# A change to a kernel

A Trainium2 kernel in raw Bass. Each change is traced through the code before it is run; then its result is given, and at the end why.

## The inputs

From the reference program:

~~~python
D_MODEL = 1024
BATCH = 1
SEQ = 512
DEPTH = 1
D_MIX = D_MODEL
D_A = D_MIX // 2
D_B = D_MIX - D_A
N_HEADS_A = 8
HEAD_DIM_A = D_A // N_HEADS_A
N_GROUPS_B = 8
GROUP_DIM_B = D_B // N_GROUPS_B
CHUNK = 128
CONV_WIDTH = 31
D_IN = 2 * D_A + 2 * D_B
D_FF = -(-8 * D_MODEL // (3 * 256)) * 256
N_MOD = 6
EPS = 1e-6
DEPTH_2 = 2
HEAD_DIM = 64
FOX_HEADS = 8
NSA_HEADS = 8
NSA_KV_GROUPS = 2
NSA_GROUP_SIZE = NSA_HEADS // NSA_KV_GROUPS
CMP_BLOCK = 32
CMP_STRIDE = 16
SLC_BLOCK = 64
N_SELECT = 16
WINDOW = 512
Q_BLOCK = 128
POOL_WINDOWS = (2, 4, 8, 16)
POOL_GROUP = D_MODEL // len(POOL_WINDOWS)
FFN_HIDDEN = -(-8 * D_MODEL // (3 * 256)) * 256
RMS_EPS = 1e-6
NEG_INF = -1e30
BIG = 1e30
N_EVEN = (DEPTH_2 + 1) // 2
N_ODD = DEPTH_2 // 2
MIX_WIDTH = (FOX_HEADS + NSA_HEADS) * HEAD_DIM
KV_DIM = NSA_KV_GROUPS * HEAD_DIM
IN_COLS = sum(IN_SIZES)
_drawn_inputs = setup_inputs
def setup_inputs(seed=0):
    out = dict(first_inputs(seed))
    for name, value in second_inputs(seed + 1).items():
        if name != "x":
            out[name + "_2"] = value
    return out
def setup_inputs(seed=0):
    import zlib
    import numpy as np
    out = dict(_drawn_inputs(seed))
    spreads = {}
    factors = {'b_in': 4.644, 'a_ln_g': 4.483, 'a_ln_b': 8.0, 'b_conv_b': 4.27, 'b_gn_b': 6.684}
    for name, (base, spread) in spreads.items():
        noise = np.random.default_rng([zlib.crc32(name.encode()), seed]).standard_normal(out[name].shape)
        drawn = base * np.exp(spread * noise) if base else spread * noise
        out[name] = __import__('jax').numpy.asarray(drawn.astype(out[name].dtype))
    for name, factor in factors.items():
        out[name] = (out[name] * factor).astype(out[name].dtype)
    return out
~~~

## The kernel

This version passes the check below. Parts that the changes do not touch are left out, as marked.

~~~python
from contextlib import ExitStack
import numpy as np
import concourse.bass as bass
from concourse import mybir
F32 = mybir.dt.float32
F32R = mybir.dt.float32r
ALU = mybir.AluOpType
ACT = mybir.ActivationFunctionType
P = 128
S = 512
D = 1024
C = D // P
TC = S // P
DA = D // 2
CA = DA // P
# ... lines 16 to 19 left out
CF = FF // P
KH = CF // 2
NH = 8
# ... lines 23 to 36 left out
NVEC = _at
ADA_N = 8
ADA_A = 2 * C
ADA_B = (ADA_N - 4) * C
ADA_C = 2 * C
PER = ADA_B // 16
R_P1 = ADA_A // 4
G = {"w_out": 2, "ffi0": 11, "ffo0": 4, "att5": 2, "att6": 4, "att_out": 2, "ffi1": 11, "ffo1": 4,
     "pool": 1, "ffi2": 11, "ffo2": 4}
ROUND, N0, O0 = {}, {}, {}
LAG = 3
_r, _b, _o = R_P1 + 4, 16, 2 + 16
for _n in ("w_out", "ffi0", "ffo0", "att5", "att6", "att_out", "ffi1", "ffo1", "pool", "ffi2", "ffo2"):
    ROUND[_n], N0[_n], O0[_n] = _r, _b, _o
    _r += G[_n]
    _b += 0 if _n == "pool" else 4 * G[_n]
    _o += 8 if _n == "pool" else (2 if _n.startswith("ffo") else 4) * G[_n]
def build_program(nc, xT, vec, ada_w, w_in, w_out, ffi, ffo, ln_rows, ws, bs, att_w, att_out, bf, pe, w1, w2,
                  pool_w, f2i, f2o, outT):
    ctx = ExitStack()
    with ctx:
        def sb(name, shape, dt=F32):
# ... lines 59 to 96 stand in the diff
            U = lb("u_act", [P, CA, S])
            V = lb("v_act", [P, CA, S])
            Y = lb("y_pad", [P, CA, S + TAPS])
            SIG = lb("sig", [P, S])
            CV = lb("conv", [P, CA, S])
            VT = lb("v_tok", [P, TC, DA])
# ... lines 103 to 109 stand in the diff
            BN = lb("bn", [P, TC, 6])
            MV = lb("mv", [P, TC, 2])
            R32 = lb("r32", [P, 3, 32])
            AAC = lb("ada_acc", [P, 2, D])
            YP = lb("y_shifted", [P, 2, 4, S + 4 * (QUADS - 1)])
            WC = lb("conv_w_tiles", [P, 2, 4 * QUADS, 32])
            D32 = lb("eye32", [P, 32])
            AWB = lb("ada_w", [P, 4, D])
            R8 = SIG[0:GB, :]
        with ExitStack() as life:
            def lb2(name, shape, dt=F32):
                return life.enter_context(nc.sbuf_tensor(name, shape, dt))
            with ExitStack() as sub:
                W1B = sub.enter_context(nc.sbuf_tensor("w1b", [P, 2, CMPB, P], F32))
            AH = lb2("ao_hi", [P, C, S], F32R)
            AL = lb2("ao_lo", [P, C, S], F32R)
            with ExitStack() as sub:
                KE = sub.enter_context(nc.sbuf_tensor("ke", [P, 2, NCMP, CMPB], F32))
            SC = lb2("scores", [P, 4, 2 * S])
            PT = lb2("p_t", [P, 2, 2 * S])
            FQ = [lb2(f"fq{i}", [P, S]) for i in range(2)]
# ... lines 131 to 138 left out
            SELB = lb2("c_selector", [P, NH, P], F32R)
            CR = lb2("c_rows", [P, S], F32R)
            W2B = lb2("w2b", [P, 2, P])
            VCT = lb2("vct", [NCMP, P])
            DM = lb2("dist", [P, S])
            MSK = lb2("mask", [P, S])
            LF = lb2("log_f_sum", [NH, S])
            PEB = lb2("peb", [P, 2, CMPB])
            SI = lb2("sel_small", [P, NH])
            BF = lb2("bf_sb", [NH, 1])
            GT = lb2("g_tok", [P, TC, 3 * NH])
            G0 = lb2("g0", [NCMP, 2, P])
            G1 = lb2("g1", [P, 2, NCMP])
            KCF = lb2("kcf", [P, 2, NCMP])
            DC = lb2("dist_cmp", [P, TC, NCMP])
            CM = lb2("mask_cmp", [P, TC, NCMP])
            ALB = lb2("alibi", [P, 2, S])
            CLB = lb2("alibi_cmp", [P, 2, TC, NCMP])
            SL = lb2("slopes", [P, NH])
            GTS = lb2("g_it", [P, 2, TC, 4])
            AST = lb2("att_stat", [P, 3, 40])
        with ExitStack() as life:
            def lb3(name, shape, dt=F32):
                return life.enter_context(nc.sbuf_tensor(name, shape, dt))
# ... lines 163 to 174 stand in the diff
        raw_used = sem("raw_block_used")
        ld_ada = [sem(f"ada_block_loaded{i}") for i in range(4)]
        ada_used = sem("ada_block_added")
        ld_late = [sem(f"late_ada_loaded{i}") for i in range(2)]
        late_mul, late_used = sem("late_ada_multiplied"), sem("late_ada_added")
        ada_mul = sem("ada_block_multiplied")
        ada_sum = sem("ada_vector_summed")
        ld_x, ld_vec, ld_ln, ld_ws, ld_bs, ld_att = (sem(n) for n in (
            "x_loaded", "vec_loaded", "ln_loaded", "ws_loaded", "bs_loaded", "att_const_loaded"))
        const_ready, pool_chain, c_ready, mod_ready = (sem(n) for n in (
            "const_ready", "pool_chain", "c_ready", "mod_ready"))
        store_done = sem("store_done")
        ld_small = sem("att_vectors_loaded")
        wait_held = sem("wait_held")
        x_ready = sem("x_final")
        n_ms = sem("norm_mean_square")
        n_rs = sem("norm_power")
        n_dg = sem("norm_diagonal")
        n_rb = sem("norm_broadcast")
        n_sq = sem("norm_squares")
        n_used = sem("norm_squares_summed")
# ... lines 196 to 218 left out
        def split_hi(n, par, s, kc, rnd, first=False):
# ... lines 220 to 222 left out
            nc.scalar.activation(WH[par][:, 0:kc * P], RAW[s][:, 0:kc * P], ACT.Copy).then_inc(whi, 1)
        def split_lo(n, par, s, kc):
            nc.vector.wait_ge(whi, n + 1)
            nc.vector.tensor_tensor(WL[par][:, 0:kc * P], RAW[s][:, 0:kc * P],
                                    WH[par][:, 0:kc * P].bitcast(F32), ALU.subtract).then_inc(wlo, 1)
# ... lines 228 to 234 left out
        def follow(name):
            return {"w_out": (C, ROUND["ffi0"]), "ffi0": (KH, ROUND["ffo0"]), "ffo0": (C, ROUND["att5"]),
                    "att5": (C, ROUND["att6"]), "att6": (C, ROUND["att_out"]), "att_out": (C, ROUND["ffi1"]),
                    "ffi1": (KH, ROUND["ffo1"]), "ffo1": None, "ffi2": (KH, ROUND["ffo2"]), "ffo2": None}[name]
        def kc_of(name):
            return KH if name.startswith("ffo") else C
# ... lines 241 to 258 left out
        def block(n, par, kc, hi, lo, k0, bank, start, stop, ready=None, between=None):
            pe_ = nc.tensor
            pe_.wait_ge(wlo, n + 1)
            for k in range(kc):
                if ready is not None:
                    pe_.wait_ge(n_lo, ready + k + 1)
                w_h, w_l = WH[par][:, k * P:(k + 1) * P], WL[par][:, k * P:(k + 1) * P]
                pe_.matmul(bank[:, :], w_h, hi[:, k0 + k, :], start=start and k == 0, stop=False)
                pe_.matmul(bank[:, :], w_h, lo[:, k0 + k, :], start=False, stop=False)
                last = pe_.matmul(bank[:, :], w_l, hi[:, k0 + k, :], start=False, stop=stop and k == kc - 1)
# ... lines 269 to 277 left out
        def pe_phase_renewed(name, q):
            pe_, n = nc.tensor, N0[name]
            def part(t, k):
                w_h, w_l = WH[t][:, k * P:(k + 1) * P], WL[t][:, k * P:(k + 1) * P]
                pe_.matmul(PS[t][:, :], w_h, HH[:, k, :], start=k == 0, stop=False)
                pe_.matmul(PS[t][:, :], w_h, HL[:, k, :], start=False, stop=False)
                return pe_.matmul(PS[t][:, :], w_l, HH[:, k, :], start=False, stop=k == C - 1)
# ... lines 285 to 301 left out
            def later(g, t):
                nc.tensor.wait_ge(ev[t % 2], O0[name] // 2 + 2 * g + t // 2)
                block(N0[name] + 4 * g + t, t % 2, C, HH, HL, 0, PS[t % 2], True, True)
# ... lines 305 to 309 left out
        def pe_down(name, hid_ready):
            with nc.tensor.Fori(0, G[name]) as g:
                for t in range(4):
                    if t % 2 == 0:
                        nc.tensor.wait_ge(ev[t // 2], O0[name] // 2 + g)
                    nc.tensor.wait_ge(hid_ready, KH * (t % 2 + 1))
                    block(N0[name] + 4 * g + t, t % 2, KH, FH, FL, KH * (t % 2), PS[t // 2],
                          t % 2 == 0, t % 2 == 1)
        def pe_sum(nj_):
            nc.tensor.wait_ge(n_acc, nj_.acc_end)
            for i in range(TC):
                m = nc.tensor.matmul(NS[:, i:i + 1], ACC[:, i * P:(i + 1) * P], ONE[:, 0:1], start=True, stop=True)
            m.then_inc(n_used, 1)
        def pe_bcast(nj_, bank=None):
            nc.tensor.wait_ge(n_dg, nj_.turn)
            nc.tensor.matmul((RB if bank is None else bank)[:, :], ONE[:, :], DG, start=True, stop=True).then_inc(n_rb, 1)
        def pe_sum_cross(nj_, js):
            nc.tensor.wait_ge(n_xms, 9 * js + 9)
            nc.tensor.wait_ge(n_mms, 9 * js + 9)
            for a, acc in enumerate((SXM, SMM)):
                for i in range(TC):
                    m = nc.tensor.matmul(NS[:, 4 + 4 * a + i:5 + 4 * a + i], acc[:, i * P:(i + 1) * P], ONE[:, 0:1],
                                         start=True, stop=True)
            m.then_inc(n_used, 1)
        def pe_bcast_next(nj_):
            nc.tensor.wait_ge(n_dg, nj_.turn)
            nc.tensor.matmul(RB2[:, :], ONE[:, :], DG, start=True, stop=True).then_inc(n_rb, 1)
        def dve_mean(nj_, width):
            nc.vector.wait_ge(n_used, nj_.used + 1)
            nc.vector.tensor_scalar(STAT[:, 0:4], NS[:, 0:4], 1.0 / width, EPS, ALU.mult, ALU.add).then_inc(n_ms, 1)
# ... lines 340 to 343 left out
        def diag(nj_, col):
            nc.vector.wait_ge(n_rs, nj_.count)
            nc.vector.tensor_tensor(DG.rearrange("p (i t) -> p i t", i=TC),
                                    IDN[:, :].rearrange("p (i t) -> p i t", i=1).to_broadcast([P, TC, P]),
                                    STAT[:, col:col + 4].rearrange("p (i t) -> p i t", t=1).to_broadcast([P, TC, P]),
                                    ALU.mult).then_inc(n_dg, 1)
        def dve_next_mean(nj_, js):
            v = nc.vector
            v.wait_ge(n_used, nj_.used + 1)
            v.tensor_tensor(STAT[:, 0:4], STAT[:, 4:8], NS[:, 8:12], ALU.mult).then_inc(n_st, 1)
            v.wait_ge(n_st, 4 * js + 1)
            v.scalar_tensor_tensor(STAT[:, 0:4], NS[:, 4:8], 2.0, STAT[:, 0:4], ALU.mult, ALU.add).then_inc(n_st, 1)
            v.wait_ge(n_st, 4 * js + 2)
            v.tensor_tensor(STAT[:, 0:4], STAT[:, 0:4], STAT[:, 4:8], ALU.mult).then_inc(n_st, 1)
            v.wait_ge(n_st, 4 * js + 3)
            v.scalar_tensor_tensor(STAT[:, 8:12], STAT[:, 0:4], 1.0 / D, STAT[:, 8:12], ALU.mult,
                                   ALU.add).then_inc(n_ms, 1)
            v.sem_inc(n_st, 1)
        def pool_rsqrt(nj_):
            nc.gpsimd.wait_ge(n_ms, nj_.count)
            nc.gpsimd.tensor_tensor(STAT[:, 4:8], STAT[:, 0:4], NHALF[:, 0:4], ALU.pow).then_inc(n_rs, 1)
        def pool_rsqrt_next(nj_):
            nc.gpsimd.wait_ge(n_ms, nj_.count)
            nc.gpsimd.tensor_tensor(STAT[:, 12:16], STAT[:, 8:12], NHALF[:, 0:4], ALU.pow).then_inc(n_rs, 1)
        def sq_p1(k):
            return (U if k < CA else V)[:, k % CA, :]
        def sq_m(k):
            return M[:, k, :]
# ... lines 372 to 375 left out
        def pool_sum(nj_, K, sq):
            nc.gpsimd.wait_ge(n_sq, nj_.sq + 1)
            for k in range(1, K):
# ... lines 379 to 381 left out
                nc.gpsimd.tensor_tensor(ACC, sq(k), sq(0) if k == 1 else ACC, ALU.add).then_inc(n_acc, 1)
        def act_parts(nj_, K, k0=0, shift=None):
            for k in range(K):
                nc.scalar.wait_ge(n_t, nj_.t + k + 1)
                if shift is None:
                    nc.scalar.activation(HH[:, k0 + k, :], TMP[:, k % 2, :], ACT.Copy).then_inc(n_hi, 1)
                else:
                    nc.scalar.activation(HH[:, k0 + k, :], TMP[:, k % 2, :], ACT.Identity,
                                         bias=shift(k)).then_inc(n_hi, 1)
        def dve_parts(nj_, K, src, gain, k0=0, shift=None, bank=None, between=None):
            nc.vector.wait_ge(n_rb, nj_.turn)
            def low(k):
                nc.vector.wait_ge(n_hi, nj_.hi + k + 1)
                hi = HH[:, k0 + k, :].bitcast(F32)
                if shift is None:
                    nc.vector.tensor_tensor(HL[:, k0 + k, :], TMP[:, k % 2, :], hi, ALU.subtract).then_inc(n_lo, 1)
                else:
                    nc.vector.scalar_tensor_tensor(HL[:, k0 + k, :], TMP[:, k % 2, :], shift(k), hi, ALU.add,
                                                   ALU.subtract).then_inc(n_lo, 1)
            for k in range(K):
                if k >= 2:
                    nc.vector.wait_ge(n_lo, nj_.lo + k - 1)
                nc.vector.scalar_tensor_tensor(TMP[:, k % 2, :], src(k), gain(k),
                                               (RB if bank is None else bank)[:, :], ALU.mult, ALU.mult).then_inc(n_t, 1)
# ... lines 406 to 410 left out
        def vcol(name, k):
            return VEC[:, COL[name] + k:COL[name] + k + 1]
        def dve_clear_acc(nj_):
            nc.vector.memset(ACC, 0.0).then_inc(n_acc, 1)
        def dve_gated(nj_, name, m, b, gate0):
            cnt = O0[name] // 2
            nc.vector.wait_ge(mm, m[1])
            nc.vector.scalar_tensor_tensor(X[:, bass.ds(m[0], 1), :], PS[b][:, :].rearrange("p (a s) -> p a s", a=1),
                                           MOD[:, bass.ds(gate0 + m[0], 1)], X[:, bass.ds(m[0], 1), :],
# ... lines 420 to 422 left out
            nc.vector.tensor_tensor(ACC, ACC, TMP[:, b, :], ALU.add).then_inc(n_acc, 1)
        def act_gated(nj_, name, m, b, half):
            nc.scalar.wait_ge(ev[b], O0[name] // 2 + half + 1)
            nc.scalar.activation(TMP[:, b:b + 1, :], X[:, bass.ds(m, 1), :], ACT.Square).then_inc(n_sq, 1)
        def act_m(nj_, name, m, b, done, gain, js):
            nc.scalar.wait_ge(mm, done)
            nc.scalar.activation(M[:, bass.ds(m, 1), :], PS[b][:, :].rearrange("p (a s) -> p a s", a=1), ACT.Copy,
                                 scale=gain)
            nc.scalar.wait_ge(n_acc, nj_.acc + m)
            if js is None:
                nc.scalar.activation(TMP[:, b, :], PS[b][:, :], ACT.Square).then_inc(ev[b], 1)
            else:
                nc.scalar.wait_ge(n_mms, 9 * js + m + 1)
                nc.scalar.activation(TMP[:, b, :], PS[b][:, :], ACT.Square)
                nc.scalar.activation(TMM[:, b, :], PS[b][:, :], ACT.Square, scale=gain).then_inc(ev[b], 1)
        def dve_clear_cross(js):
            nc.vector.memset(SXM, 0.0).then_inc(n_xms, 1)
            nc.vector.memset(SMM, 0.0).then_inc(n_mms, 1)
        def dve_cross(m, b, js):
            nc.vector.tensor_tensor(TXM[:, b:b + 1, :], M[:, bass.ds(m, 1), :], X[:, bass.ds(m, 1), :],
                                    ALU.mult).then_inc(n_xm, 1)
            nc.vector.wait_ge(n_mms, 9 * js + m + 1)
            nc.vector.tensor_tensor(SMM, SMM, TMM[:, b, :], ALU.add).then_inc(n_mms, 1)
            nc.vector.wait_ge(n_xm, 8 * js + m + 1)
            nc.vector.wait_ge(n_xms, 9 * js + m + 1)
            nc.vector.tensor_tensor(SXM, SXM, TXM[:, b, :], ALU.add).then_inc(n_xms, 1)
        def dve_m(nj_, name, m, b, half, js):
            nc.vector.wait_ge(ev[b], O0[name] // 2 + half + 1)
            nc.vector.wait_ge(n_acc, nj_.acc + m + 1)
            nc.vector.tensor_tensor(ACC, ACC, TMP[:, b, :], ALU.add).then_inc(n_acc, 1)
            if js is not None:
                dve_cross(m, b, js)
        def dve_add_normed(nj_, xs):
            nc.vector.wait_ge(n_rb, nj_.turn)
            def add(k):
                nc.vector.wait_ge(n_t, nj_.t + k + 1)
                nc.vector.tensor_tensor(X[:, k, :], X[:, k, :], TMP[:, k % 2, :], ALU.add).then_inc(xs, 1)
            for k in range(C):
                if k >= 2:
                    nc.vector.wait_ge(xs, k - 1)
                nc.vector.tensor_tensor(TMP[:, k % 2, :], M[:, k, :], RB[:, :], ALU.mult).then_inc(n_t, 1)
# ... lines 464 to 466 left out
        def dve_renew(r, q, js, xs, gain, use, spread=True, under_power=None, under_broadcast=None):
# ... lines 468 to 474 left out
            for k in range(C):
                if k >= 2:
                    nc.vector.wait_ge(xs, k - 1)
                nc.vector.tensor_tensor(TMP[:, k % 2, :], M[:, k, :], RB[:, :], ALU.mult).then_inc(n_t, 1)
                nc.vector.wait_ge(n_t, r.t + k + 1)
                nc.vector.tensor_tensor(X[:, k, :], X[:, k, :], TMP[:, k % 2, :], ALU.add).then_inc(xs, 1)
# ... lines 481 to 488 left out
        def dve_low(q, xs, gain):
            def use(k):
                nc.vector.wait_ge(n_hi, q.hi + k + 1)
                nc.vector.scalar_tensor_tensor(HL[:, k, :], X[:, k, :], gain(k), HH[:, k, :].bitcast(F32), ALU.mult,
                                               ALU.subtract).then_inc(n_lo, 1)
            return use
        def act_renewed(q, js, xs, gain):
            for k in range(C):
                nc.scalar.wait_ge(xs, k + 1)
                nc.scalar.activation(HH[:, k, :], X[:, k, :], ACT.Copy, scale=gain(k)).then_inc(n_hi, 1)
            nc.scalar.wait_ge(n_rb, q.turn)
            nc.scalar.activation(RQ, RB2[:, :], ACT.Copy).then_inc(rq_ready, 1)
        ff = [{k: sem(f"ffn{j}_{k}") for k in ("silu", "hid", "hid_hi", "hid_lo")} for j in range(3)]
        xs = [sem(f"x_renewed{j}") for j in range(5)]
        def act_ffi(name, s, g, t):
            j, o = 2 * g + t // 2, O0[name] // 2 + 2 * g + t // 2
            if t % 2 == 0:
                nc.scalar.wait_ge(mm, N0[name] + 4 * g + t + 1)
                nc.scalar.activation(TMP[:, t // 2, :], PS[0][:, :], ACT.Silu).then_inc(ev[0], 1)
            else:
                nc.scalar.wait_ge(ev[1], o + 1)
                nc.scalar.activation(FH[:, bass.ds(j, 1), :], TMP2[:, t // 2:t // 2 + 1, :],
                                     ACT.Copy).then_inc(s["hid_hi"], 1)
        def act_ffi_scaled(name, s, g, t):
            j = 2 * g + t // 2
            if t % 2 == 0:
                nc.scalar.wait_ge(ev[0], O0[name] // 2 + j + 1)
                nc.scalar.activation(TMP[:, t // 2, :], TMP[:, t // 2, :], ACT.Silu).then_inc(s["silu"], 1)
            else:
                nc.scalar.wait_ge(s["hid"], j + 1)
                nc.scalar.activation(FH[:, bass.ds(j, 1), :], TMP2[:, t // 2:t // 2 + 1, :],
                                     ACT.Copy).then_inc(s["hid_hi"], 1)
        def dve_ffi_scaled(name, s, g, t, rq):
            j = 2 * g + t // 2
            nc.vector.wait_ge(mm, N0[name] + 4 * g + t + 1)
            if t % 2 == 0:
                nc.vector.wait_ge(rq_ready, rq)
                nc.vector.tensor_tensor(TMP[:, t // 2, :], PS[0][:, :], RQ, ALU.mult).then_inc(ev[0], 1)
            else:
                nc.vector.wait_ge(s["silu"], j + 1)
                nc.vector.wait_ge(wlo, N0[name] + 4 * g + t + 2)
                nc.vector.tensor_tensor(TMP2[:, t // 2, :], TMP[:, t // 2, :], PS[1][:, :],
                                        ALU.mult).then_inc(ev[1], 1)
                nc.vector.wait_ge(ev[1], O0[name] // 2 + j + 1)
                nc.vector.tensor_tensor(TMP2[:, t // 2, :], TMP2[:, t // 2, :], RQ, ALU.mult).then_inc(s["hid"], 1)
                nc.vector.wait_ge(s["hid_hi"], j + 1)
                nc.vector.tensor_tensor(FL[:, bass.ds(j, 1), :], TMP2[:, t // 2:t // 2 + 1, :],
                                        FH[:, bass.ds(j, 1), :].bitcast(F32), ALU.subtract).then_inc(s["hid_lo"], 1)
        def dve_ffi(name, s, g, t):
            j, o = 2 * g + t // 2, O0[name] // 2 + 2 * g + t // 2
            if t % 2 == 1:
# ... lines 540 to 542 left out
                nc.vector.tensor_tensor(TMP2[:, t // 2, :], TMP[:, t // 2, :], PS[1][:, :],
                                        ALU.mult).then_inc(ev[1], 1)
                nc.vector.wait_ge(s["hid_hi"], j + 1)
                nc.vector.tensor_tensor(FL[:, bass.ds(j, 1), :], TMP2[:, t // 2:t // 2 + 1, :],
# ... lines 547 to 563 left out
        blk = ctx.enter_context(nc.Block())
        @blk.sync
        def _(sp):
            sp.dma_start(VEC[:, :], vec).then_inc(ld_vec, 16)
            def load(s, src, width):
                sp.dma_start(RAW[s][:, 0:width], src).then_inc(ld[s], 16)
# ... lines 570 to 573 left out
            sp.dma_start(X[:, :, :], xT).then_inc(ld_x, 16)
# ... lines 575 to 620 left out
            stream("ffo0", ffo, KH * P)
# ... lines 622 to 625 left out
            stream("ffo1", f2o, KH * P)
# ... lines 627 to 633 left out
            stream("ffo2", f2o, KH * P, base=16)
            for k in range(C):
                sp.wait_ge(xs[4], k + 1)
                sp.dma_start(outT[:, k, :], X[:, k, :]).then_inc(store_done, 16)
            sp.wait_ge(store_done, 16 * C)
        @blk.gpsimd
        def _(pool):
# ... lines 641 to 645 left out
            chain(pool.memset(IDN[:, :], 0.0))
            chain(pool.affine_select(out=IDN[:, :], in_=IDN[:, :], compare_op=ALU.not_equal, fill=1.0, base=0,
                                     pattern=[[-1, P]], channel_multiplier=1))
            chain(pool.memset(NHALF[:, :], -0.5))
# ... lines 650 to 661 left out
            chain(pool.tensor_tensor(D32[:, :], IDN[:, 0:32], IDN[:, 32:64], ALU.add))
            for t in (2, 3):
                chain(pool.tensor_tensor(D32[:, :], D32[:, :], IDN[:, 32 * t:32 * t + 32], ALU.add))
            pool.memset(ONE[:, :], 1.0).then_inc(const_ready, 1)
# ... lines 666 to 669 left out
            def conv_tiles(c):
                w = VEC[:, COL["conv_w"] + 32 * c:COL["conv_w"] + 32 * c + 32]
# ... lines 672 to 684 left out
            pool.tensor_tensor(STAT[:, 12:16], STAT[:, 8:12], NHALF[:, :], ALU.pow).then_inc(j1["rsv"], 1)
# ... lines 686 to 690 left out
            chain(pool.memset(LACC, 0.0))
            def late_load(i, src):
                pool.dma_start(LW[:, i % 2, :], src).then_inc(ld_late[i % 2], 16)
            for i in range(2):
                late_load(i, ada_w[ADA_A + ADA_B + i])
            for i in range(ADA_C):
                w, acc = LW[:, i % 2, :], LACC[:, i // C, :]
                pool.wait_ge(ld_late[i % 2], 16 * (i // 2 + 1))
                pool.tensor_scalar(w, w, CACT[:, i % C:i % C + 1], None, ALU.mult).then_inc(late_mul, 1)
# ... lines 700 to 734 left out
            for r in range(4):
                chain(pool.affine_select(out=SI[:, :], in_=SI[:, :], compare_op=ALU.not_equal, fill=-1.0, base=-32 * r,
                                         pattern=[[-1, NH]], channel_multiplier=1))
            for h in range(NH):
                chain(pool.memset(SL[:, h:h + 1], 2.0 ** -(h + 1)))
            pool.memset(STAT[:, 15:16], 0.0).then_inc(const_ready, 1)
# ... lines 741 to 743 left out
            for g in range(4):
                w, pair_ = 2 ** (g + 1), PA[:, :, g, :]
                chain(pool.memset(pair_, 1.0 / w))
                for c in range(w - 1):
                    chain(pool.memset(PA[:, 0, g, c:c + 1], 1.0 / (c + 1)))
# ... lines 749 to 752 left out
                for v in range(2):
                    ins = pool.tensor_tensor(PA[:, v, g, 0:P], PA[:, v, g, 0:P], IDN[:, :], ALU.subtract)
# ... lines 755 to 762 left out
        def _(pe_):
            def ada_sums(j, bank, sem_, count):
                pe_.wait_ge(sem_, count)
                for k in range(C):
                    acc = (AAC[:, j % 2, :] if j < ADA_N - 2 else LACC[:, j - ADA_N + 2, :])[:, k * P:(k + 1) * P]
                    m = pe_.matmul(bank[:, C * j + k:C * j + k + 1], acc, ONE[:, 0:1],
# ... lines 769 to 775 left out
            def first_two(n, bank_count, order, ready):
                def part(t, k, e):
                    w_h, w_l = WH[t][:, k * P:(k + 1) * P], WL[t][:, k * P:(k + 1) * P]
                    pe_.matmul(PS[t][:, :], w_h, HH[:, k, :], start=e == 0, stop=False)
                    pe_.matmul(PS[t][:, :], w_h, HL[:, k, :], start=False, stop=False)
                    return pe_.matmul(PS[t][:, :], w_l, HH[:, k, :], start=False, stop=e == C - 1)
# ... lines 782 to 815 left out
            def group_var(c):
                pe_.wait_ge(j1["sq"], c + 1)
                for i in range(TC):
                    m = pe_.matmul(NS[:, 8 * i + 2 * c:8 * i + 2 * c + 2], TMP[:, c % 2, i * P:(i + 1) * P],
                                   GSEL[:, :], start=True, stop=True)
                m.then_inc(j1["var"], 1)
            def group_turn():
                pe_.wait_ge(j1["rc"], 1)
                for i in range(TC):
                    m = pe_.transpose(NS[0:GB, i * P:(i + 1) * P], R32[:, 2, 8 * i:8 * i + 8], IDN[:, :])
# ... lines 826 to 832 left out
            def v_tokens():
# ... lines 834 to 837 left out
                for i in range(TC):
                    for c in range(CA):
                        m = pe_.transpose((PS[2], PS[3], PS[4], PS[7])[i][:, c * P:(c + 1) * P],
                                          V[:, c, i * P:(i + 1) * P], IDN[:, :])
# ... lines 842 to 855 left out
            for n in range(2, 16):
                pe_.wait_ge(ev[n % 2], n // 2 + 1)
                block(n, n % 2, C, HH, HL, 0, PS[n % 2], True, True)
# ... lines 859 to 884 left out
            for n in range(2, C):
                pe_.wait_ge(ev[n % 2], O0["w_out"] // 2 + n // 2)
                block(N0["w_out"] + n, n % 2, C, HH, HL, 0, PS[n % 2], True, True)
# ... lines 888 to 890 left out
            pe_phase("ffi0", HH, HL, nj["n2"].lo)
# ... lines 892 to 898 left out
            def lin(name, g, t, ready=None, between=None):
                pe_.wait_ge(ev[t % 2], O0[name] // 2 + 2 * g + t // 2)
                block(N0[name] + 4 * g + t, t % 2, C, HH, HL, 0, PS[t % 2], True, True, ready, between)
# ... lines 902 to 905 left out
            for i in range(TC):
                m = pe_.transpose(PS[5][:, i * P:i * P + 3 * NH], NG[:, i * P:(i + 1) * P], IDN[0:3 * NH, 0:3 * NH])
# ... lines 908 to 911 left out
            def v_turn(dst, bank, wait_for, cnt, done, src):
                pe_.wait_ge(wait_for, cnt)
                for i in range(TC):
                    m = pe_.transpose(bank[:, i * P:(i + 1) * P], src[:, i * P:(i + 1) * P], IDN[:, :])
# ... lines 916 to 927 left out
            def lin_step(name, j, k, first=None, last=None):
                t, n = j % 2, N0[name] + j
                hi, lo = (AH, AL) if name == "att_out" else (HH, HL)
# ... lines 931 to 935 left out
                w_h, w_l = WH[t][:, k * P:(k + 1) * P], WL[t][:, k * P:(k + 1) * P]
# ... lines 937 to 941 left out
            def cmp_tail(sl):
                if sl == 3:
                    for kv in range(2):
                        pe_.wait_ge(a5["g0"], kv + 1)
                        pe_.transpose(PS[2 + kv][:, 128:128 + NCMP], G0[:, kv, :], IDN[0:NCMP, 0:NCMP]).then_inc(a5["g1t"], 1)
# ... lines 947 to 951 left out
                elif sl == 8:
                    pe_.wait_ge(a5["kcf"], 2)
                    pe_.transpose(PS[2][0:NCMP, 384:384 + P], KCF[:, 1, :], IDN[:, :]).then_inc(a5["vct"], 1)
                    v_turn(VWT, PS[5], ev[1], O0["att5"] // 2 + 4, a5["vt"], VF)
            def fv_turn(it):
# ... lines 957 to 961 left out
                for i in range(TC):
                    m = pe_.transpose(TB[:, 0, i * P:(i + 1) * P], VF[:, i * P:(i + 1) * P], IDN[:, :])
                m.then_inc(a6["fvt"], 1)
            def qk(it, x):
# ... lines 966 to 975 left out
                if kind == "cmp":
                    for i in range(TC):
                        for half in range(2):
                            q = slice(64 * half, 64 * half + 64)
                            m = pe_.matmul(QB[:, half, i * NCMP:(i + 1) * NCMP], NQ[par][q, i * P:(i + 1) * P],
                                           KCF[q, 0, :], start=True, stop=True)
                else:
                    L = (i + 1) * P
                    if kind == "fox":
                        for half in range(2):
                            q = slice(64 * half, 64 * half + 64)
                            pe_.matmul(QB[:, half, 0:L], SELB[q, 2 * it + half, :], CR[q, 0:L], start=True, stop=False)
                    for half in range(2):
# ... lines 989 to 991 left out
                        m = pe_.matmul(QB[:, half, 0:L], lhs, rhs, start=kind != "fox", stop=True)
                m.then_inc(a6["qk"], 1)
            def turn(it, x):
# ... lines 995 to 1001 left out
                if kind == "cmp":
                    for half in range(2):
                        for i in range(TC):
                            o = (half * TC + i) * NCMP
                            m = pe_.transpose(TB[0:NCMP, half, i * P:(i + 1) * P], SC[:, X_ % 4, o:o + NCMP], IDN[:, :])
                else:
                    for half in range(2):
                        sc = halves(SC, X_ % 4)[half]
                        for j in range(i + 1):
                            m = pe_.transpose(TB[:, half, j * P:(j + 1) * P], sc[:, j * P:(j + 1) * P], IDN[:, :])
                m.then_inc(a6["tr"], 1)
            def pv(it, x):
# ... lines 1014 to 1020 left out
                bank = PS[6] if kind == "fox" else PS[7]
                pt = halves(PT, X_ % 2)
                if kind == "cmp":
                    for i in range(TC):
                        for half in range(2):
                            q = slice(64 * half, 64 * half + 64)
                            m = pe_.matmul(bank[q, i * P:(i + 1) * P], VCT[:, q], pt[half][0:NCMP, i * P:(i + 1) * P],
                                           start=i == 0, stop=False, skip_group_check=True)
                else:
                    vt = {"fox": FVT, "slc": VST, "win": VWT}[kind]
                    for j in range(i + 1):
                        for half in range(2):
                            q = slice(64 * half, 64 * half + 64)
                            m = pe_.matmul(bank[q, i * P:(i + 1) * P], vt[:, j, q], pt[half][:, j * P:(j + 1) * P],
# ... lines 1035 to 1113 left out
        def _(act):
            act.wait_ge(ld_vec, 16)
            act.activation(CACT[:, :], VEC[:, COL["c"]:COL["c"] + C], ACT.Silu).then_inc(c_ready, 1)
# ... lines 1117 to 1121 left out
            def before_block(n):
# ... lines 1123 to 1126 left out
                if n in (5, 7, 9, 11):
# ... lines 1128 to 1131 left out
                    act.activation(TMP[:, c % 2, :], CV[:, c, :], ACT.Square).then_inc(j1["sq"], 1)
# ... lines 1133 to 1135 left out
                if n == 13:
                    act.wait_ge(j1["r8t"], 1)
                    act.activation(R8[:, :], NS[0:GB, :], ACT.Copy).then_inc(j1["r8"], 1)
# ... lines 1139 to 1145 left out
            for n in range(16):
# ... lines 1147 to 1153 left out
                if n < 8:
                    if n % 2 == 0:
                        act.activation(V[:, c, :], PS[0][:, :], ACT.Identity, bias=vcol("b_in", n)).then_inc(ev[0], 1)
# ... lines 1157 to 1160 left out
                elif n < 12:
                    if n == 8:
                        act.wait_ge(j1["y"], CA)
                    act.activation(V[:, n - 8, :], PS[b][:, :], ACT.Gelu, bias=vcol("b_in", n)).then_inc(ev[b], 1)
# ... lines 1165 to 1169 left out
            act_squares(nj["na"], CA, lambda k: YA[:, k, :], lambda k: act.wait_ge(j1["ya"], k + 1), sq_p1)
# ... lines 1171 to 1178 left out
            act_squares(nj["q0"], C, lambda k: X[:, k, :], lambda k: act.wait_ge(xs[0], k + 1), sq_m)
            act_parts(nj["q0"], C)
            def evac5(g, t):
                act.wait_ge(mm, N0["att5"] + 4 * g + t + 1)
                bank, b = PS[t % 2], t % 2
                if (g, t) == (0, 0):
                    act.wait_ge(ld_small, 16 * 3)
                    act.activation(LX, bank[0:NH, :], ACT.Identity, bias=BF[:, 0:1]).then_inc(ev[b], 1)
                    act.wait_ge(a5["abs"], 1)
                    act.activation(LE, LA, ACT.Exp, scale=-1.0).then_inc(a5["ex"], 1)
                    act.wait_ge(a5["ex"], 1)
                    act.activation(LA, LE, ACT.Ln, bias=1.0).then_inc(a5["lnx"], 1)
                elif (g, t) == (0, 1):
                    act.activation(NG, bank[0:3 * NH, :], ACT.Sigmoid).then_inc(ev[b], 1)
                elif (g, t) == (1, 0):
                    act.activation(KS[:, :], bank[:, :], ACT.Copy).then_inc(ev[b], 1)
                elif (g, t) == (1, 1):
                    act.activation(VF[:, :], bank[:, :], ACT.Copy).then_inc(ev[b], 1)
                    act.wait_ge(a5["vt"], 1)
                    act.activation(VST[:, :, :], PS[4][:, :].rearrange("p (a b) -> p a b", a=TC), ACT.Copy).then_inc(a5["vtc"], 1)
                elif (g, t) == (1, 2):
                    act.activation(KW[:, :], bank[:, :], ACT.Copy).then_inc(ev[b], 1)
                elif (g, t) == (1, 3):
                    act.activation(VF[:, :], bank[:, :], ACT.Copy).then_inc(ev[b], 1)
# ... lines 1203 to 1229 left out
            def take(it, x):
# ... lines 1231 to 1237 left out
                act.activation(dst[:, :, 0:L], TB[0:rows, :, 0:L], ACT.Copy).then_inc(a6["pt"], 1)
# ... lines 1239 to 1303 left out
            def pool_scaled(g):
                act.wait_ge(n_rs, nj["q2"].count)
                for i in range(TC):
                    act.wait_ge(p10["z"], 2 * g + i // 2 + 1)
                    act.activation(ZT[:, i, 256 * g:256 * g + 256],
                                   PS[2 + 2 * (g % 2) + i // 2][:, 256 * (i % 2):256 * (i % 2) + 256], ACT.Copy,
                                   scale=STAT[:, 12 + i:13 + i]).then_inc(p10["zt"], 1)
            def pool_squares(o):
# ... lines 1312 to 1321 left out
                act.activation(SMM if o == 0 else TMM[:, b, :], PS[b][:, :], ACT.Square,
                               scale=PG[:, o:o + 1]).then_inc(ev[b], 1)
# ... lines 1324 to 1333 left out
        def _(dve):
            dve.wait_ge(c_ready, 1)
            for i in range(ADA_A):
# ... lines 1337 to 1340 left out
                if k == 0:
                    dve.tensor_scalar(AAC[:, j, :], RAW[i % 4][:, 0:D], CACT[:, 0:1], None, ALU.mult).then_inc(raw_used, 1)
# ... lines 1343 to 1350 left out
            dve.tensor_tensor(MOD[:, 0:16], PS[5][:, 0:16], VEC[:, COL["ada_b"]:COL["ada_b"] + 16], ALU.add).then_inc(mod_ready, 2)
# ... lines 1352 to 1359 left out
            def ada_add(i):
# ... lines 1361 to 1364 left out
                if k == 0:
                    dve.wait_ge(ada_sum, j + 1)
                    dve.tensor_scalar(AAC[:, j % 2, :], AWB[:, i % 4, :], CACT[:, 0:1], None, ALU.mult).then_inc(ada_used, 1)
# ... lines 1368 to 1375 left out
            for n in range(16):
# ... lines 1377 to 1380 left out
                if n == 12:
                    dve.wait_ge(j1["var"], CA)
                    dve.tensor_scalar(R32[:, 0, :], NS[:, 0:32], EPS, None, ALU.add).then_inc(j1["v32"], 1)
# ... lines 1384 to 1392 left out
                if n < 8 and n % 2:
                    c = n // 2
                    dve.wait_ge(ev[1], c + 2)
                    dve.tensor_tensor(Y[:, c, TAPS - 1:TAPS - 1 + S], V[:, c, :], SIG[:, :], ALU.mult).then_inc(j1["y"], 1)
# ... lines 1397 to 1399 left out
                if n == 13:
# ... lines 1401 to 1407 left out
                    dve.tensor_scalar(STAT[:, 8:12], MV[:, :, 1], EPS, None, ALU.add).then_inc(j1["msv"], 1)
# ... lines 1409 to 1418 left out
            for c in range(CA):
# ... lines 1420 to 1425 left out
                dve.tensor_tensor(YA[:, c, :], YA[:, c, :], U[:, c, :], ALU.mult).then_inc(j1["ya"], 1)
# ... lines 1427 to 1435 left out
            dve.tensor_tensor(MOD[:, 16:40], PS[5][:, 16:40], VEC[:, COL["ada_b"] + 16:COL["ada_b"] + 40], ALU.add).then_inc(mod_ready, 1)
            dve.tensor_tensor(PG[:, :], VEC[:, COL["pool_s"]:COL["pool_s"] + C],
                              VEC[:, COL["norm_g2"] + 40:COL["norm_g2"] + 48], ALU.mult).then_inc(mod_ready, 1)
# ... lines 1439 to 1452 left out
            dve.tensor_tensor(MOD[:, 40:48], PS[5][:, 40:48], VEC[:, COL["ada_b"] + 40:COL["ada_b"] + 48], ALU.add).then_inc(mod_ready, 1)
# ... lines 1454 to 1456 left out
            dve.tensor_tensor(MOD[:, 48:64], PS[5][:, 48:64], VEC[:, COL["ada_b"] + 48:COL["ada_b"] + 64], ALU.add).then_inc(mod_ready, 1)
# ... lines 1458 to 1465 left out
            for k in range(C):
# ... lines 1467 to 1471 left out
                dve.tensor_scalar(X[:, k, :], TMP[:, k % 2, :], MOD[:, 48 + k:49 + k], None, ALU.add).then_inc(xs[0], 1)
# ... lines 1473 to 1478 left out
            def evac5(g, t):
                done_n = N0["att5"] + 4 * g + t + 1
                if (g, t) == (0, 0):
                    dve.wait_ge(ev[0], O0["att5"] // 2 + 1)
                    dve.scalar_tensor_tensor(LA, LX, -1.0, LX, ALU.mult, ALU.max).then_inc(a5["abs"], 1)
                    dve.memset(LF[:, :], 1.0).then_inc(a5["lf"], 1)
                    dve.wait_ge(a5["lnx"], 1)
                    dve.scalar_tensor_tensor(LE, LX, 0.0, LA, ALU.min, ALU.subtract).then_inc(a5["lf"], 1)
                    dve.wait_ge(a5["lf"], 2)
                    dve.tensor_tensor_scan(LF[:, :], ONES_ROW, LE, 0.0, ALU.mult, ALU.add).then_inc(a5["cs"], 1)
                elif t in (2, 3) and g == 0:
# ... lines 1490 to 1498 left out
                    if kv == 0:
                        dve.wait_ge(a5["ngt"], 1)
                        dve.tensor_copy(GT[:, :, :], PS[5][:, :].rearrange("p (i t) -> p i t", i=TC)[:, :, 0:3 * NH]).then_inc(a5["ctc"], 1)
                        dve.wait_ge(const_ready, 3)
                        dve.memset(CR[:, :].bitcast(F32), 0.0).then_inc(a5["cr"], 1)
                        dve.tensor_copy(SELB[:, :, :], SI[:, :].rearrange("p (h t) -> p h t", t=1).to_broadcast([P, NH, P])).then_inc(a5["cr"], 1)
                        dve.wait_ge(a5["cr"], 1)
                        dve.wait_ge(a5["cs"], 1)
                        for r in (0, 64):
                            dve.tensor_copy(CR[r:r + NH, :], LF[:, :]).then_inc(a5["ctc"], 1)
                        dve.wait_ge(a5["ctc"], 2)
                        for r in (32, 96):
                            dve.tensor_tensor(CR[r:r + NH, :], LF[:, :], CR[0:NH, :].bitcast(F32), ALU.subtract).then_inc(a5["cr"], 1)
# ... lines 1512 to 1528 left out
            def score(it, x):
# ... lines 1530 to 1536 left out
                if kind == "cmp":
# ... lines 1538 to 1543 left out
                    dve.tensor_reduce(AST[:, 0, 32:40], sc3, mybir.AxisListType.X, ALU.max).then_inc(a6["cs"], 1)
# ... lines 1545 to 1555 left out
            def norm(it, x):
# ... lines 1557 to 1559 left out
                if kind == "cmp":
# ... lines 1561 to 1567 left out
                    dve.tensor_reduce(AST[:, 1, 32:40], sc3, mybir.AxisListType.X, ALU.add).then_inc(a6["cm"], 1)
# ... lines 1569 to 1629 left out
            def pool_sums(o):
                b = o % 2
                dve.wait_ge(ev[b], O0["pool"] // 2 + o // 2 + 1)
                if o == 0:
                    dve.tensor_tensor(SXM, M[:, 0, :], X[:, 0, :], ALU.mult).then_inc(n_xms, 2)
# ... lines 1635 to 1638 left out
                dve.tensor_tensor(ACC, ACC, TMP[:, b, :], ALU.add).then_inc(n_acc, 1)
                dve.tensor_tensor(TXM[:, b, :], M[:, o, :], X[:, o, :], ALU.mult).then_inc(n_xm, 1)
                dve.wait_ge(n_mms, 18 + o + 1)
                dve.tensor_tensor(SMM, SMM, TMM[:, b, :], ALU.add).then_inc(n_mms, 1)
                dve.wait_ge(n_xm, 16 + o)
                dve.wait_ge(n_xms, 18 + o + 1)
                dve.tensor_tensor(SXM, SXM, TXM[:, b, :], ALU.add).then_inc(n_xms, 1)
# ... lines 1646 to 1716 left out
~~~

## The check

Each version is built for the chip and then run in the instruction-level simulator with its race detector on. The run must end, and the outputs must be finite and agree with the reference within bounds. A version can fail by a data race, a semaphore race, a deadlock, NaN or inf, wrong values, a read of memory that it has not written, or a refusal by the build. The simulator fills memory that was never written with NaN and refuses most reads of bytes that still belong to an earlier tile.

## Change 1, to the kernel above

~~~diff
--- before.py
+++ after.py
@@ -59,38 +59,6 @@
             return ctx.enter_context(nc.sbuf_tensor(name, shape, dt))
         def sem(name):
             return ctx.enter_context(nc.semaphore(name))
-        RAW = [sb(f"raw{i}", [P, KH * P]) for i in range(4)]
-        WH = [sb(f"w_hi{i}", [P, KH * P], F32R) for i in range(2)]
-        WL = [sb(f"w_lo{i}", [P, KH * P], F32R) for i in range(2)]
-        X = sb("x_res", [P, C, S])
-        with ExitStack() as sub:
-            PA = sub.enter_context(nc.sbuf_tensor("pool_window", [P, 2, 4, 144], F32))
-            PWG = sub.enter_context(nc.sbuf_tensor("pool_w_gained", [P, 4, S], F32))
-        HH = sb("h_hi", [P, C, S], F32R)
-        with ExitStack() as sub:
-            HS = sub.enter_context(nc.sbuf_tensor("h_scratch", [P, C, S], F32))
-        HL = sb("h_lo", [P, C, S], F32R)
-        TMP = sb("tmp", [P, 2, S])
-        TMP2 = sb("tmp2", [P, 2, S])
-        VEC = sb("vec_sb", [P, NVEC])
-        MOD = sb("mod", [P, 64])
-        GS = sb("gs", [P, 3, C])
-        PG = sb("pool_gs", [P, C])
-        CACT = sb("c_act", [P, C])
-        IDN = sb("ident", [P, P])
-        ONE = sb("ones", [P, P])
-        STAT = sb("stat", [P, 16])
-        NHALF = sb("nhalf", [P, 4])
-        ACC = TMP2[:, 0, :]
-        DG = TMP2[:, 1, :]
-        LX, LA, LE, NG = TMP[0:NH, 0, :], TMP[0:NH, 1, :], TMP2[0:NH, 0, :], TMP2[0:3 * NH, 1, :]
-        PS = [ctx.enter_context(nc.psum_tensor(f"bank{i}", [P, S], F32)) for i in range(2)]
-        QB = ctx.enter_context(nc.psum_tensor("bank23", [P, 2, S], F32))
-        TB = ctx.enter_context(nc.psum_tensor("bank45", [P, 2, S], F32))
-        PS += [QB[:, 0, :], QB[:, 1, :], TB[:, 0, :], TB[:, 1, :]]
-        PS += [ctx.enter_context(nc.psum_tensor(f"bank{i}", [P, S], F32)) for i in (6, 7)]
-        NS, RB, RB2 = PS[6], PS[7], PS[5]
-        PAD = sb("pad_to_row", [P, 20])
         with ExitStack() as life:
             def lb(name, shape, dt=F32):
                 return life.enter_context(nc.sbuf_tensor(name, shape, dt))
@@ -103,7 +71,6 @@
             LNR = lb("ln_rows_sb", [P, 2, DA])
             WS = lb("ws_sb", [P, HA, P])
             BS = lb("bs_sb", [P, CA, P])
-            YA = V
             GD = lb("gd", [P, P])
             GSEL = lb("gsel", [P, 2])
             SELG = lb("selg", [GB, CA, P])
@@ -163,12 +130,46 @@
             FH = lb3("hid_hi", [P, CF, S], F32R)
             FL = lb3("hid_lo", [P, CF, S], F32R)
             M = lb3("m_out", [P, C, S])
-            RQ = M[:, 0, :]
-            SXM, SMM = HS[:, 6, :], HS[:, 7, :]
-            TXM, TMM = HS[:, 2:4, :], HS[:, 4:6, :]
-            LW, LACC = (M[:, 4 * i:4 * i + 4, :].rearrange("p (r a) s -> p r (a s)", r=2) for i in range(2))
         with ExitStack() as life:
             ZT = life.enter_context(nc.sbuf_tensor("pool_z_tok", [P, TC, D], F32))
+        sb("lives_end", [P, 26760])
+        RAW = [sb(f"raw{i}", [P, KH * P]) for i in range(4)]
+        WH = [sb(f"w_hi{i}", [P, KH * P], F32R) for i in range(2)]
+        WL = [sb(f"w_lo{i}", [P, KH * P], F32R) for i in range(2)]
+        X = sb("x_res", [P, C, S])
+        with ExitStack() as sub:
+            PA = sub.enter_context(nc.sbuf_tensor("pool_window", [P, 2, 4, 144], F32))
+            PWG = sub.enter_context(nc.sbuf_tensor("pool_w_gained", [P, 4, S], F32))
+        HH = sb("h_hi", [P, C, S], F32R)
+        with ExitStack() as sub:
+            HS = sub.enter_context(nc.sbuf_tensor("h_scratch", [P, C, S], F32))
+        HL = sb("h_lo", [P, C, S], F32R)
+        TMP = sb("tmp", [P, 2, S])
+        TMP2 = sb("tmp2", [P, 2, S])
+        VEC = sb("vec_sb", [P, NVEC])
+        MOD = sb("mod", [P, 64])
+        GS = sb("gs", [P, 3, C])
+        PG = sb("pool_gs", [P, C])
+        CACT = sb("c_act", [P, C])
+        IDN = sb("ident", [P, P])
+        ONE = sb("ones", [P, P])
+        STAT = sb("stat", [P, 16])
+        NHALF = sb("nhalf", [P, 4])
+        ACC = TMP2[:, 0, :]
+        DG = TMP2[:, 1, :]
+        LX, LA, LE, NG = TMP[0:NH, 0, :], TMP[0:NH, 1, :], TMP2[0:NH, 0, :], TMP2[0:3 * NH, 1, :]
+        PS = [ctx.enter_context(nc.psum_tensor(f"bank{i}", [P, S], F32)) for i in range(2)]
+        QB = ctx.enter_context(nc.psum_tensor("bank23", [P, 2, S], F32))
+        TB = ctx.enter_context(nc.psum_tensor("bank45", [P, 2, S], F32))
+        PS += [QB[:, 0, :], QB[:, 1, :], TB[:, 0, :], TB[:, 1, :]]
+        PS += [ctx.enter_context(nc.psum_tensor(f"bank{i}", [P, S], F32)) for i in (6, 7)]
+        NS, RB, RB2 = PS[6], PS[7], PS[5]
+        PAD = sb("pad_to_row", [P, 20])
+        RQ = M[:, 0, :]
+        SXM, SMM = HS[:, 6, :], HS[:, 7, :]
+        TXM, TMM = HS[:, 2:4, :], HS[:, 4:6, :]
+        LW, LACC = (M[:, 4 * i:4 * i + 4, :].rearrange("p (r a) s -> p r (a s)", r=2) for i in range(2))
+        YA = V
         ld = [sem(f"raw_loaded{i}") for i in range(4)]
         whi, wlo, mm = sem("w_hi_ready"), sem("w_lo_ready"), sem("block_multiplied")
         ev = [sem(f"bank{i}_evacuated") for i in range(2)]
~~~

### Trace

1. Hunks in order.
 - Hunk 1 removes the persistent block: `RAW`, `WH`, `WL`, `X`, `PA`/`PWG`, `HH`, `HS`, `HL`, `TMP`, `TMP2`, the small tensors, all PSUM tensors and `PAD`.
 - Hunk 2 removes `YA = V` from the first life.
 - Hunk 3 removes the views `RQ`, `SXM, SMM`, `TXM, TMM` and `LW, LACC` from the third life, adds `sb("lives_end", [P, 26760])` after the `ZT` life, then restates the whole persistent block, the views and `YA`. No engine instruction, semaphore or wait changes.

2. Which addresses move? Allocation in nested `ExitStack` scopes behaves as a stack. Before, the persistent tensors sat at the bottom and each `with ExitStack() as life` started above `PAD`. Now each life starts at the bottom and frees on exit, `lives_end` takes the same bottom bytes, and `RAW` begins above it. `lives_end` is 26760 × 4 = 107040 B per partition. The question is whether every life ends at or below 107040. If not, its tail shares bytes with `RAW[0]`.

3. First life, in bytes, taking 32 taps (`conv_w` has 32 columns per chunk), `QUADS` = 8, `HA` = 8, `GB` at most 128 partitions.
 - `U` 8192, `V` 8192, `Y` 4·544·4 = 8704, `SIG` 2048, `CV` 8192, `VT` 8192: 43520.
 - `LNR` 4096, `WS` 4096, `BS` 2048: 53760. `GD` 512, `GSEL` 8, `SELG` 2048: 56328.
 - `BN` 96, `MV` 32, `R32` 384: 56840. `AAC` 8192, `YP` 2·4·540·4 = 17280, `WC` 8192, `D32` 128, `AWB` 16384: 107016.
 With `GSEL` rounded up to 32 B the end is 107040, the reserved size exactly. `AWB` then touches `RAW[0]` but does not enter it. The constants for taps and quads are in omitted lines; the exact match supports them.

4. Third life: `CF` is 2816/128 = 22, so `FH` 22·2048 = 45056, `FL` 45056, `M` 16384: 106496, which is 544 B below the reserve. `ZT` is 4·1024·4 = 16384, ending far below it.

5. Second life: `W1B` is 2·32·128·4 = 32768 and is freed before `AH` and `AL`, which fill the same 32768. `KE` is freed before `SC` and, at 2·31·32·4 = 7936 B, fits inside its 16384. Then `SC` and `PT` bring 57344, `FQ` 61440, `SELB`, `CR`, `W2B`, `VCT` 69120, `DM`, `MSK`, `LF` 75264, and `PEB` to `AST` about 84180. Lines 131 to 138 are left out. The room for them is about 22.8 KB, or eleven [P, S] tensors. The printed uses name two `NQ`, `KS`, `KW`, `VF`, `VST`, `VWT`, `FVT` and key tensors for fox, around ten. This remains open as the one unprinted sum; nothing printed shows it exceeding the reserve.

6. Does the total still fit? The new top is persistent + 107040. The old top was persistent + the widest life, and the widest life is at least the first one, 107040 under the sizes in step 3. So the new top is not above the old top, which built. 107040 is 3345·32, so a 32 B rounding leaves the persistent block's internal gaps as they were.

7. Are the overlays inside the persistent block kept? `PA` (2·4·144·4 = 4608) plus `PWG` (8192) is 12800, inside `HH`'s 16384, in the same order. `HS` is 16384 and is exactly `HL`. `SXM`, `TXM` and `TMM` index `HS` as before. The same bytes are shared by the same pairs, and their waits are unchanged.

8. New sharing between lives: all lives began at one common base before and do so now, so their offsets relative to one another are the same. `AAC`, `AWB`, `LW` and `LACC` keep their relations to `FH`, `M` and the rest. `lives_end` is never read or written, so its unwritten bytes reach nothing.

9. Names: is anything used before its definition? The printed life blocks use only `nc`, sizes and `SIG` (`R8 = SIG[0:GB, :]`). The views that need `HS` or `M` stand after both. `V` is not rebound before `YA = V`. `TMP` and `TMP2` precede `ACC`, `DG`, `LX`. Lines 131 to 138 could hold an alias of a persistent tensor; none is visible.

10. PSUM: the order is still `bank0`, `bank1`, `bank23`, `bank45`, `bank6`, `bank7`, with no other PSUM allocation printed among the lives, so banks are unchanged. All tensors keep their partitions, so the start-quadrant rules for VectorE see the same starts.

11. Weighing: the change relocates memory and keeps every printed alias. The riskiest access is the `AWB` load at the end of the first life against `RAW[0]`, closed by `sb("lives_end", [P, 26760])`, whose 107040 B equal that life's extent. The residual risk is the unprinted part of the second life. The forecast is a pass.

Verdict before the run: it passes the check (chance of passing: 88 in 100).

### Result

The version passed the check.

## Why change 1 passed

A near version failed with a data race:

~~~text
RaceCondition: Single-core race (core 0)
WRITE(ada_w) without proper synchronization with prior op READ(raw0) which is DVE instruction #19, but this WRITE is only synchronized with DVE instructions through #18. The current op is SDMA packets on HWDGE queue of SP (qSPDynamicHW) engines 0,1,2,3,4,5,6,7,8,9,10,11,12,13,14,15 (#25 on engine 0).
Prior Instruction I-6986 : DVE TensorTensor wait:S[w_hi_ready]>=1 out=[dt.float32r@w_lo0_set:[[1408, 128], [1, 1024]]] in=[dt.float32@raw0_set:[[1408, 128], [1, 1024]], dt.float32@w_hi0_set:[[1408, 128], [1, 1024]]] op=AluOpType.subtract  update:S[w_lo_ready]++1
[cut]
~~~

From that version to this one:

~~~diff
--- before.py
+++ after.py
@@ -133,5 +133,5 @@
         with ExitStack() as life:
             ZT = life.enter_context(nc.sbuf_tensor("pool_z_tok", [P, TC, D], F32))
-        sb("lives_end", [P, 26624])
+        sb("lives_end", [P, 26760])
         RAW = [sb(f"raw{i}", [P, KH * P]) for i in range(4)]
         WH = [sb(f"w_hi{i}", [P, KH * P], F32R) for i in range(2)]
~~~

The place most easily broken is the top of the lives. `sb("lives_end", [P, 26760])` reserves 26760 × 4 = 107040 B per partition, and `RAW` starts directly above. The printed shapes of the first life, with 32 taps and 8 quads, add up to 107016 B, or 107040 B once padded to a multiple of 32 B. Its last tensor is `AWB = lb("ada_w", [P, 4, D])`, so `AWB` ends at `raw0` and does not enter it.

The near version reserved 26624 × 4 = 106496 B. That is exactly `FH`, `FL` and `M` of the third life, 544 B less than the padded first life. The tail of `AWB`, in its slot 3, then lay over the first bytes of `raw0`. The message names that pair: WRITE(ada_w) on the SP queue against READ(raw0) by the DVE subtract I-6986 of `split_lo`, DVE instruction #19, while the write was ordered only through #18. The waits for `AWB` protect its own slots and not the reader of `raw0`.

The rule comes from the code's own allocation: memory placed after freed scopes must start above the largest of them where nothing orders the overlap. The pass also indicates that the partly unprinted second life causes no such race here.

On a chip. No chip run of this version is shown, and a pass in the simulator leaves that open.

The trace in hindsight. The forecast was right. Step 3 decided it: recounted with its assumed constants, the first life is 107016 B, padded 107040 B, the reserve exactly. Step 4's 106496 B and its 544 B shortfall also recount correctly, and they are the near version's reserve. Step 3 took taps, quads and `HA` from constants in omitted lines; the near version's race on `ada_w` and `raw0` shows only that this life ends above 106496 B. The exact match does not fix the taps either: 31 taps, the reference's `CONV_WIDTH`, would give 107000 B and the same 107040 B once each tensor is padded to 32 B. Step 5 guessed at the omitted tensors of the second life, and step 9 left possible aliases there open; the pass shows only that neither caused a fault in this run. Step 2 assumed stack-like reuse, which the message confirms by showing `ada_w` over `raw0`.

To carry over. When persistent buffers are moved above scoped lifetimes through a fixed reserve, add up every lifetime in bytes with padding and compare the largest with the reserve. The last tensor of the longest lifetime is the first that would overlap its new neighbour.
